# A change to a kernel

A Trainium2 kernel in Tile. Each change is traced through the code before it is run; then its result is given, and at the end why.

## The reference

~~~python
import math
import jax, jax.numpy as jnp
from jax import lax
import numpy as np
D_MODEL = 1024
BATCH = 1
SEQ = 1024
DEPTH = 2
N_A_LAYERS = DEPTH // 2
N_B_LAYERS = DEPTH - N_A_LAYERS
CONV_WIDTH = 31
N_HEADS = 16
N_KV_HEADS = 4
HEAD_DIM = 64
Q_PER_KV = N_HEADS // N_KV_HEADS
WINDOW = 128
BLOCK = 128
ROPE_DIM = HEAD_DIM // 4
ROPE_THETA = 500000.0
D_FF = 4 * D_MODEL
PLE_DIM = 256
DEEPNORM_ALPHA = (2 * DEPTH) ** 0.25
DEEPNORM_BETA = (8 * DEPTH) ** -0.25
LN_EPS = 1e-5
kernel_name = "yoco_conformer_swa_sink_deepnorm"
def layer_norm(x, g, b):
    xf = x.astype(jnp.float32)
    mu = jnp.mean(xf, axis=-1, keepdims=True)
    var = jnp.mean(jnp.square(xf - mu), axis=-1, keepdims=True)
    y = (xf - mu) * lax.rsqrt(var + LN_EPS)
    return (y * g.astype(jnp.float32) + b.astype(jnp.float32)).astype(x.dtype)
def rope_tables(seq_len):
    pos = jnp.arange(seq_len, dtype=jnp.float32)
    inv_freq = ROPE_THETA ** (-jnp.arange(0, ROPE_DIM, 2, dtype=jnp.float32) / ROPE_DIM)
    ang = pos[:, None] * inv_freq[None, :]
    return jnp.cos(ang)[:, None, :], jnp.sin(ang)[:, None, :]
def partial_rope(t, cos, sin):
    half = ROPE_DIM // 2
    x1 = t[..., :half].astype(jnp.float32)
    x2 = t[..., half:ROPE_DIM].astype(jnp.float32)
    rot = jnp.concatenate([x1 * cos - x2 * sin, x2 * cos + x1 * sin], axis=-1).astype(t.dtype)
    return jnp.concatenate([rot, t[..., ROPE_DIM:]], axis=-1)
def conformer_conv(x, w_in, b_in, w_dw, b_dw, ln_g, ln_b, w_out, b_out):
    h = x @ w_in + b_in
    a, gate = jnp.split(h, 2, axis=-1)
    h = a * jax.nn.sigmoid(gate)
    h = lax.conv_general_dilated(
        h, w_dw[:, None, :], window_strides=(1,), padding=[(CONV_WIDTH - 1, 0)],
        dimension_numbers=("NWC", "WIO", "NWC"), feature_group_count=D_MODEL) + b_dw
    h = jax.nn.silu(layer_norm(h, ln_g, ln_b))
    return h @ w_out + b_out
def shared_banded_kv(x, w_k, w_v, cos, sin):
    B, T, _ = x.shape
    nb = T // BLOCK
    k = partial_rope((x @ w_k).reshape(B, T, N_KV_HEADS, HEAD_DIM), cos, sin)
    v = (x @ w_v).reshape(B, T, N_KV_HEADS, HEAD_DIM)
    def band(t):
        tb = t.reshape(B, nb, BLOCK, N_KV_HEADS, HEAD_DIM)
        prev = jnp.pad(tb, ((0, 0), (1, 0), (0, 0), (0, 0), (0, 0)))[:, :-1]
        return jnp.concatenate([prev, tb], axis=2)
    return band(k), band(v)
def band_mask(nb):
    n = jnp.arange(nb)[:, None, None]
    a = jnp.arange(BLOCK)[None, :, None]
    s = jnp.arange(2 * BLOCK)[None, None, :]
    qpos = n * BLOCK + a
    kpos = (n - 1) * BLOCK + s
    rel = qpos - kpos
    return (kpos >= 0) & (rel >= 0) & (rel < WINDOW)
def swa_sink_attention(x, w_q, sinks, w_o, kk, vv, cos, sin):
    B, T, _ = x.shape
    nb = T // BLOCK
    q = partial_rope((x @ w_q).reshape(B, T, N_HEADS, HEAD_DIM), cos, sin)
    q = q.reshape(B, nb, BLOCK, N_KV_HEADS, Q_PER_KV, HEAD_DIM)
    scores = jnp.einsum("bnqkgd,bnskd->bnkgqs", q, kk,
                        preferred_element_type=jnp.float32) * (1.0 / math.sqrt(HEAD_DIM))
    mask = band_mask(nb)[None, :, None, None]
    scores = jnp.where(mask, scores, -jnp.inf)
    sink = sinks.astype(jnp.float32).reshape(1, 1, N_KV_HEADS, Q_PER_KV, 1, 1)
    lse = jnp.logaddexp(jax.nn.logsumexp(scores, axis=-1, keepdims=True), sink)
    probs = jnp.exp(scores - lse).astype(vv.dtype)
    out = jnp.einsum("bnkgqs,bnskd->bnqkgd", probs, vv)
    return out.reshape(B, T, N_HEADS * HEAD_DIM) @ w_o
def sq_relu_mlp(x, w_up, w_down):
    return jnp.square(jax.nn.relu(x @ w_up)) @ w_down
def setup_inputs(seed: int = 0) -> dict:
    key = jax.random.key(seed)
    ks = jax.random.split(key, 32)
    f32 = jnp.float32
    def nrm(k, shape, scale):
        return jax.random.normal(k, shape, f32) * scale
    def gain(k, shape):
        return 1.0 + 0.02 * jax.random.normal(k, shape, f32)
    D = D_MODEL
    HD = N_HEADS * HEAD_DIM
    KVD = N_KV_HEADS * HEAD_DIM
    return {
        "x": nrm(ks[0], (BATCH, SEQ, D), 1.0),
        "p": nrm(ks[1], (DEPTH, BATCH, SEQ, PLE_DIM), 1.0),
        "conv_w_in": nrm(ks[2], (N_A_LAYERS, D, 2 * D), D ** -0.5),
        "conv_b_in": nrm(ks[3], (N_A_LAYERS, 2 * D), 0.02),
        "conv_w_dw": nrm(ks[4], (N_A_LAYERS, CONV_WIDTH, D), CONV_WIDTH ** -0.5),
        "conv_b_dw": nrm(ks[5], (N_A_LAYERS, D), 0.02),
        "conv_ln_g": gain(ks[6], (N_A_LAYERS, D)),
        "conv_ln_b": nrm(ks[7], (N_A_LAYERS, D), 0.02),
        "conv_w_out": nrm(ks[8], (N_A_LAYERS, D, D), D ** -0.5 * DEEPNORM_BETA),
        "conv_b_out": nrm(ks[9], (N_A_LAYERS, D), 0.02),
        "kv_w_k": nrm(ks[10], (D, KVD), D ** -0.5),
        "kv_w_v": nrm(ks[11], (D, KVD), D ** -0.5),
        "attn_w_q": nrm(ks[12], (N_B_LAYERS, D, HD), D ** -0.5),
        "attn_sinks": nrm(ks[13], (N_B_LAYERS, N_HEADS), 0.5),
        "attn_w_o": nrm(ks[14], (N_B_LAYERS, HD, D), HD ** -0.5 * DEEPNORM_BETA),
        "mix_ln_g": gain(ks[15], (DEPTH, D)),
        "mix_ln_b": nrm(ks[16], (DEPTH, D), 0.02),
        "mlp_w_up": nrm(ks[17], (DEPTH, D, D_FF), D ** -0.5),
        "mlp_w_down": nrm(ks[18], (DEPTH, D_FF, D), D_FF ** -0.5 * DEEPNORM_BETA),
        "mlp_ln_g": gain(ks[19], (DEPTH, D)),
        "mlp_ln_b": nrm(ks[20], (DEPTH, D), 0.02),
        "ple_w_proj": nrm(ks[21], (DEPTH, PLE_DIM, D), PLE_DIM ** -0.5),
        "ple_w_gate": nrm(ks[22], (DEPTH, D, D), D ** -0.5),
    }
def reference(x, p, conv_w_in, conv_b_in, conv_w_dw, conv_b_dw, conv_ln_g, conv_ln_b,
              conv_w_out, conv_b_out, kv_w_k, kv_w_v, attn_w_q, attn_sinks, attn_w_o,
              mix_ln_g, mix_ln_b, mlp_w_up, mlp_w_down, mlp_ln_g, mlp_ln_b,
              ple_w_proj, ple_w_gate):
    T = x.shape[1]
    cos, sin = rope_tables(T)
    kk = vv = None
    for i in range(DEPTH):
        if i < N_A_LAYERS:
            y = conformer_conv(x, conv_w_in[i], conv_b_in[i], conv_w_dw[i], conv_b_dw[i],
                               conv_ln_g[i], conv_ln_b[i], conv_w_out[i], conv_b_out[i])
        else:
            if i == N_A_LAYERS:
                kk, vv = shared_banded_kv(x, kv_w_k, kv_w_v, cos, sin)
            j = i - N_A_LAYERS
            y = swa_sink_attention(x, attn_w_q[j], attn_sinks[j], attn_w_o[j], kk, vv, cos, sin)
        x = layer_norm(DEEPNORM_ALPHA * x + y, mix_ln_g[i], mix_ln_b[i])
        x = layer_norm(DEEPNORM_ALPHA * x + sq_relu_mlp(x, mlp_w_up[i], mlp_w_down[i]),
                       mlp_ln_g[i], mlp_ln_b[i])
        x = x + (p[i] @ ple_w_proj[i]) * jax.nn.sigmoid(x @ ple_w_gate[i])
    return x
_drawn_inputs = setup_inputs
def setup_inputs(seed=0):
    import zlib
    import numpy as np
    out = dict(_drawn_inputs(seed))
    spreads = {}
    factors = {'conv_b_in': 8.0,
     'conv_b_dw': 7.799,
     'conv_ln_g': 8.0,
     'conv_ln_b': 8.0,
     'conv_b_out': 4.578,
     'attn_sinks': 8.0}
    for name, (base, spread) in spreads.items():
        noise = np.random.default_rng([zlib.crc32(name.encode()), seed]).standard_normal(out[name].shape)
        drawn = base * np.exp(spread * noise) if base else spread * noise
        out[name] = __import__('jax').numpy.asarray(drawn.astype(out[name].dtype))
    for name, factor in factors.items():
        out[name] = (out[name] * factor).astype(out[name].dtype)
    return out
~~~

## The kernel

This version passes the check below. Parts that the changes do not touch are left out, as marked.

~~~python
import contextlib
import numpy as np
import concourse.bacc as _bacc
import concourse.bass as bass
import concourse.tile as tile
from concourse import mybir
from concourse.bass_utils import run_bass_kernel_spmd as _run
F32 = mybir.dt.float32
F32R = mybir.dt.float32r
AF = mybir.ActivationFunctionType
ALU = mybir.AluOpType
AXIS = mybir.AxisListType.X
P = 128
T = 1024
D = 1024
KB = D // P
NT = T // P
HT = 512
# ... lines 19 to 21 left out
ROPE = 16
# ... lines 23 to 25 left out
NFF = 4 * D // P
# ... lines 27 to 32 left out
EC = SHIFTS * P
# ... lines 34 to 42 left out
PLAIN = 2
# ... lines 44 to 46 left out
GATE_GROUPS = (
    (((0, 1, 2, 3), (4, 5, 6, 7)), ((0, 1, 2, 3), (4, 5, 6, 7))),
    (((0, 1, 2, 3), (4, 5, 6, 7)), ((0, 1, 2, 3), (4, 5), (6,), (7,))),
)
PAIRS = ((0, 1), (2, 3), (4, 5), (6, 7))
MIX_GROUPS = (
    (((0, 1, 2, 3), (4, 5, 6, 7)), PAIRS), (PAIRS, PAIRS),
# ... lines 54 to 60 stand in the diff
GATE_PLAIN = (0, 1, 2, 3), (0, 1, 2, 3)
MADE = (5, 6)
GATE_TAG = "t"
# ... lines 64 to 72 stand in the diff
URGENT = 200
PLAN = (
    {
        0: [("query", 0, 0, (1,))], 1: [("query", 0, 1, (1,))], 2: [("query", 0, 2, (1,))],
        3: [("query", 1, 0, (0,))], 4: [("query", 1, 1, (0,))], 5: [("query", 1, 2, (0,))],
        6: [("load",)], 7: [("query", 1, 0, (1,))],
    },
# ... lines 80 to 85 left out
LANDING = dict(scr=4000.0, qd=5000.0, kd=5000.0, ad=5500.0, zd=6500.0, wsum=5000.0, proj=4500.0, xsp=4000.0, hid=4500.0, gpart=4500.0)
# ... lines 87 to 101 left out
def _np_rearrange(a, pat, kw):
# ... lines 103 to 106 left out
    for g, n in zip(left, a.shape):
# ... lines 108 to 118 left out
    a = a.reshape(shape).transpose([names.index(k) for g in right for k in g])
    return a.reshape([int(np.prod([size[k] for k in g])) for g in right])
class Buf:
    def __init__(self, tag, shape, dtype, space):
# ... lines 123 to 126 left out
        self.end = 0.0
        self.cells = {}
class View:
# ... lines 130 to 134 left out
    def __getitem__(self, k):
        if not isinstance(k, tuple):
            k = (k,)
        p = self.parts
        if isinstance(k[0], slice):
# ... lines 140 to 180 left out
class Recorder:
    def __init__(self):
        self.ops = []
# ... lines 184 to 191 left out
    def slots(self, tag, names):
        self.tags[tag] = dict(free=[(0.0, n) for n in names], queue=[])
# ... lines 194 to 197 left out
        o.deps, o.outs, o.bufs, o.left, o.ready, o.end = {}, [], {}, 0, 0.0, 0.0
# ... lines 199 to 203 left out
    def tile(self, tag, shape, dtype=F32, space="SB"):
        b = Buf(tag, list(shape), dtype, space)
        o = self._op("alloc", "alloc", (), {})
        o.alloc = b
        b.maker = o
        return View(b, np.arange(int(np.prod(shape[1:]))).reshape(shape[1:]), shape[0])
# ... lines 210 to 245 left out
    def later(self, by):
        self.offset += by
        yield
        self.offset -= by
# ... lines 250 to 281 left out
    def schedule(self):
# ... lines 283 to 305 left out
        order = []
# ... lines 307 to 446 left out
class Emit:
# ... lines 448 to 456 left out
    def sb(self, tag, dt=F32, n=HT):
        return self.nc.tile(tag, (P, n), dt)
# ... lines 459 to 467 left out
    def prep(self, ap, blocks=None, gate=None):
        nc = self.nc
        raw = nc.tile("raw", (P, 1024), F32)
        wh = nc.tile("wh", (P, 1024), F32R)
        wl = nc.tile("wl", (P, 1024), F32R)
        if blocks:
            for j, kb in enumerate(blocks):
                cs = slice(j * 256, (j + 1) * 256)
# ... lines 476 to 508 left out
    def transpose4(self, srcs, slack=0.0):
# ... lines 510 to 517 left out
    def spot(self, q, t):
        sl = (slice(None), slice(4 * q, 4 * q + 4), slice(t * P, (t + 1) * P))
        return self.xTh[sl], self.xTl[sl]
# ... lines 521 to 528 left out
    def row_forms(self, xt, t):
        nc = self.nc
        tt, sub, add = nc.vector.tensor_tensor, ALU.subtract, ALU.add
# ... lines 532 to 548 left out
        s3 = self.sb("z")
        tt(out=s3, in0=r[0], in1=p0, op=sub)
        s2 = self.sb("z")
        tt(out=s2, in0=p1, in1=s3, op=sub)
# ... lines 553 to 555 left out
        tt(out=r[0], in0=s2, in1=r[0], op=add)
# ... lines 557 to 559 left out
        tt(out=r[1], in0=r[1], in1=s2, op=sub)
# ... lines 561 to 563 left out
        for n, at in ((3, t), (4, t - 4)):
# ... lines 565 to 603 left out
    def tok_group(self, tiles, us, last=False):
        pss = [self.ps() for t in tiles]
        for u, (wh, wl) in enumerate(us):
# ... lines 607 to 632 left out
    def load_xT(self, h, kb, queue):
        raw = self.xraw[kb, h] = self.sb("XA"[h])
# ... lines 635 to 637 left out
    def differences(self, k):
        tt = self.nc.vector.tensor_tensor
        b11, b12, b21, b22 = (self.xraw[kb, h] for kb in (k, k + 4) for h in range(2))
        tt(out=b12, in0=b12, in1=b11, op=ALU.subtract)
        tt(out=b22, in0=b22, in1=b12, op=ALU.subtract)
        tt(out=b11, in0=b22, in1=b11, op=ALU.subtract)
        tt(out=b21, in0=b21, in1=b22, op=ALU.subtract)
# ... lines 645 to 650 left out
            hi = self.sb("B", F32R)
# ... lines 652 to 655 left out
    def conv(self):
# ... lines 657 to 679 left out
                both = self.sb("zz", F32R, 2 * HT)
# ... lines 681 to 689 left out
        def conv_in(c):
            us = ws.get(2)
            for h in (0, 1) if c == 0 else (1, 0):
                pp = [self.ps() for s in range(2)]
                def part(s, kb):
                    wh, wl = us[kb // 4]
                    o = (kb % 4) * 256 + (1 - s) * P
                    tr = [(wh[:, o : o + P], wl[:, o : o + P], *self.xs(kb, h * HT, HT))]
                    self.mm3(pp[s], tr, kb == 0, kb == KB - 1)
# ... lines 699 to 718 left out
        def conv_seven(c):
            B = {
# ... lines 721 to 726 left out
            def part(ps, tag):
                v = self.sb(tag)
                nc.scalar.activation(v, ps, AF.Identity, bias=ba[:, c : c + 1], scale=1.0)
                return v
# ... lines 731 to 769 left out
        def taps(c):
            for jj in range(2):
                pss = [self.ps() for k in range(2)]
                for j in range(2):
# ... lines 774 to 781 left out
                    for k in range(2):
                        e = self.sb("E", F32R, EC)
                        if c == 7 or (c, jj) == (6, 1):
                            raw = self.sb("B", n=EC // 2)
                        elif k:
                            raw = spread[:, j * EC // 2 : (j + 1) * EC // 2]
                        else:
                            raw = self.sb("bo", n=EC // 2)
# ... lines 790 to 802 left out
                y = self.sb("A")
# ... lines 804 to 836 left out
        def reload(q, cols):
            for h in range(2):
                for f in range(PH):
                    k = h * PH + f
                    at = slice(q * HT + cols.start, q * HT + cols.stop)
# ... lines 842 to 879 left out
        last = None
# ... lines 881 to 884 left out
        ready = 4 * (PLAIN - 1)
        made = 0
        for n in range(32 + LAG):
# ... lines 888 to 902 left out
            if n == 30 + LAG:
                last = nc.ops[-1]
# ... lines 905 to 921 left out
        for h in range(2):
            conv_ln(h)
            done.append(self.xTl.buf.last)
        self.x = []
        for t in range(NT):
            xt = self.pair("BE"[t // 4])
            for q in range(2):
                with nc.after((last, done[0])[t // 4]):
# ... lines 930 to 936 left out
    def embed(self, i, cols, tag, tiles=None):
        for k in self.embed_tiles(i, cols, tag, tiles):
            pass
    def embed_tiles(self, i, cols, tag, tiles=None):
# ... lines 941 to 944 left out
        for n, (q, w) in enumerate(zip(cols, wk)):
            for t in tiles[n] if tiles else range(NT):
                ps = self.ps()
                tr = []
                for kb in range(2):
                    tk = slice(t * P, (t + 1) * P)
                    cs = slice(kb * HT, (kb + 1) * HT)
                    tr.append((pk[kb][0][:, tk], pk[kb][1][:, tk], w[0][:, cs], w[1][:, cs]))
# ... lines 953 to 960 left out
    def mix_out(self, i, w, gb, gate):
# ... lines 962 to 964 left out
        for cc in range(2):
            us = ws.get(4)
            for g in MIX_GROUPS[i][cc]:
                pss = self.tok_group(g, us, last=g is MIX_GROUPS[i][cc][-1])
                for ps, t in zip(pss, g):
# ... lines 970 to 973 left out
    def square(self, src, tag="t"):
# ... lines 975 to 977 left out
        sq = r if src.buf.space == bass.MemoryType.PSUM else src
        nc.scalar.activation(sq, r, AF.Square)
        return sq
    def store(self, i, f, what, src):
        o = f % 4 // 2 * HT
        self.nc.sync.dma_start(self.hid[i][f // 4, what][:, o : o + HT], src)
    def keep(self, i, f, c, new=True):
        nc = self.nc
        sub, add = ALU.subtract, ALU.add
        w = nc.tile("zz", (P, 1024), F32)
        s1, s2 = w[:, 0:HT], w[:, HT : 2 * HT]
        nc.vector.tensor_tensor(out=s1, in0=c[0, 1], in1=c[1, 1], op=add)
        self.store(i, f, "s1", s1)
        if new:
            self.store(i, f, (1, 1), c[1, 1])
        nc.vector.tensor_tensor(out=s2, in0=s1, in1=c[0, 0], op=sub)
        self.store(i, f, "s2", s2)
        s3, s4 = c[0, 1], c[1, 0] if not new else s1 if f >= NFF - 4 else self.sb("t")
        nc.vector.tensor_tensor(out=s3, in0=c[0, 0], in1=s3, op=sub)
        self.store(i, f, "s3", s3)
        if new:
            self.store(i, f, (0, 0), c[0, 0])
        nc.vector.tensor_tensor(out=s4, in0=c[1, 0], in1=s2, op=sub)
        self.store(i, f, "s4", s4)
        if new:
            self.store(i, f, (1, 0), c[1, 0])
    def head_forms(self, i, f):
        c = {}
        o = f % 4 // 2 * HT
        for k, tag in (((0, 1), "v"), ((1, 1), "z"), ((0, 0), "A"), ((1, 0), "z")):
            c[k] = self.sb(tag)
            self.nc.sync.dma_start(c[k], self.hid[i][0, k][:, o : o + HT])
# ... lines 1010 to 1028 stand in the diff
        b = {}
        for j, q, tag in ((0, 0, "v"), (0, 1, "A"), (1, 1, "z"), (1, 0, "z")):
            b[j, q] = self.sb(tag)
            cols = slice(k % 2 * HT, (k % 2 + 1) * HT)
            nc.sync.dma_start(b[j, q], self.d["w_gate"][1, q, 2 * j + k // 2][:, cols])
        b11, b12, b22, b21 = b.values()
        sub = ALU.subtract
        cols = slice(k * HT, (k + 1) * HT)
        nc.slack = LOADED
        hs = {}
        for n, out, x, y in ((1, b11, b12, b11), (3, b12, b22, b12), (2, b22, b22, b11), (4, b21, b21, b22)):
            nc.vector.tensor_tensor(out=out, in0=x, in1=y, op=sub)
            hs[n] = out
        for n in (3, 1, 4, 2):
# ... lines 1043 to 1045 left out
            nc.vector.tensor_tensor(out=lo, in0=hs[n], in1=hi.bitcast(F32), op=sub)
            nc.sync.dma_start(self.gpart[n, 1][:, cols], hs[n])
        nc.slack = 0.0
    def gate_plain(self, n, k):
        nc = self.nc
        q, j = ((0, 0), (0, 1), (1, 1))[n - 5]
        cols = slice(k * HT, (k + 1) * HT)
        v, hi = self.sb("A"), self.sb(GATE_TAG, F32R)
# ... lines 1054 to 1057 left out
        nc.sync.dma_start(self.gpart[n, 0][:, cols], hi.bitcast(F32))
        nc.sync.dma_start(self.gpart[n, 1][:, cols], v)
        nc.slack = 0.0
    def gate_made(self, n, u):
        nc = self.nc
        w = nc.tile("wh", (P, 1024), F32R), nc.tile("wl", (P, 1024), F32R)
        for k in range(2):
# ... lines 1065 to 1074 stand in the diff
        self.mm3(ps, [
            (wh[:, kb * P : (kb + 1) * P], wl[:, kb * P : (kb + 1) * P], *self.xs(kb, h * HT, HT)) for kb in range(KB)
        ])
        return self.square(ps)
    def pair_units(self, srcs):
        nc = self.nc
        raw, S = {}, {}
        L, R = slice(0, HT), slice(HT, 2 * HT)
        def slot(srcs, parts):
            wh = nc.tile("wh", (P, 1024), F32R)
            wl = nc.tile("wl", (P, 1024), F32R)
            for s, c in zip(srcs, parts):
                nc.scalar.copy(wh[:, c], s)
                nc.vector.tensor_tensor(out=wl[:, c], in0=s, in1=wh[:, c].bitcast(F32), op=ALU.subtract)
            return wh, wl
        def load(k):
            raw[k] = nc.tile("raw", (P, 1024), F32)
            nc.sync.dma_start(raw[k], srcs[k])
        def u0():
            load(0)
            wh = nc.tile("wh", (P, 1024), F32R)
            wl = nc.tile("wl", (P, 1024), F32R)
            nc.scalar.copy(wh, raw[0])
            nc.vector.tensor_tensor(out=wl, in0=raw[0], in1=wh.bitcast(F32), op=ALU.subtract)
            return wh, wl
        def u1():
            load(1)
            S[1], S[2] = self.sb("g"), self.sb("g")
            nc.vector.tensor_tensor(out=S[1], in0=raw[1][:, L], in1=raw[1][:, R], op=ALU.add)
            nc.vector.tensor_tensor(out=S[2], in0=S[1], in1=raw[0][:, L], op=ALU.subtract)
            return slot((S[2], S[1]), (L, R))
        def u2():
            S[3], S[4] = self.sb("g"), self.sb("g")
            nc.vector.tensor_tensor(out=S[3], in0=raw[0][:, L], in1=raw[1][:, L], op=ALU.subtract)
            nc.vector.tensor_tensor(out=S[4], in0=raw[0][:, R], in1=S[2], op=ALU.subtract)
            return slot((S[3], S[4]), (L, R))
        def u3():
            return slot((raw[1][:, R],), (L,))
        return [u0, u1, u2, u3]
    def half_product(self, u, half, B, ps=None):
        wh, wl = u
# ... lines 1116 to 1118 left out
        self.mm3(ps, [
            (wh[:, o + k * P : o + (k + 1) * P], wl[:, o + k * P : o + (k + 1) * P], *B[k]) for k in range(4)
        ], not more, True, more)
        return ps
    def token_forms(self, tags):
        nc = self.nc
        def quarter(k, h):
            return [x[:, k, h * HT : (h + 1) * HT] for x in (self.xTh, self.xTl)]
        def f(x):
            return x.bitcast(F32)
        def tt(a, b, op, out=None):
            o = self.sb("z") if out is None else out
            nc.vector.tensor_tensor(out=o, in0=a, in1=b, op=op)
            return o
        def two(tag):
            return self.pair(tag, F32R)
        forms = {j: [None] * 4 for j in range(1, 5)}
        raw = {}
        sub, add = ALU.subtract, ALU.add
        for k in range(4):
            b11, b12, b21, b22 = quarter(k, 0), quarter(k, 1), quarter(k + 4, 0), quarter(k + 4, 1)
            t1 = tt(f(b12[0]), f(b11[0]), sub)
            lo = tt(f(b12[1]), f(b11[1]), sub)
            tt(t1, lo, add, t1)
            t2 = tt(f(b22[0]), t1, sub)
            tt(t2, f(b22[1]), add, t2)
            for j, r in ((2, t2), (1, t1)):
                forms[j][k] = two(tags[j])
                self.split(r, *forms[j][k])
            raw[k] = t2
            t3 = tt(t2, f(b11[0]), sub)
            tt(t3, f(b11[1]), sub, t3)
            forms[3][k] = two(tags[3])
            self.split(t3, *forms[3][k])
            t4 = tt(f(b21[0]), t2, sub)
            tt(t4, f(b21[1]), add, t4)
            forms[4][k] = two(tags[4])
            self.split(t4, *forms[4][k])
        return forms
    def mlp(self, i):
        nc, d, ws = self.nc, self.d, self.ws
        tags, xtags = (dict(zip((2, 1, 3, 4), "XAEB")), "EB") if i == 0 else (dict(zip((2, 1, 3, 4), "XEAB")), "AB")
        first, pairs = list(range(HEAD[i])), list(range(HEAD[i], NFF, 2))
        ws.add(*[d["w_up"][i, f] for f in first])
        for f in pairs:
            ws.add(*self.pair_units([d["w_up"][i, f + k] for k in range(2)]))
        us = ws.get(len(first))
        for h in range(2):
            for f in first:
                self.store(i, f, (f % 2, h), self.up(f, h, us[f]))
        ws.done(len(first))
# ... lines 1170 to 1182 left out
        for m, f in enumerate(pairs):
# ... lines 1184 to 1199 left out
            prod(w34, 1, plain[1, 1], p)
            c12 = self.square(p, "z")
            prod(w, 0, T[4], r)
            ws.done(2)
            self.square(plus(c21, r), "z")
            with nc.later(DEFER if f == pairs[-1] else 0):
                self.keep(i, f, {(0, 0): c11, (0, 1): c12, (1, 0): c21, (1, 1): c22})
# ... lines 1207 to 1213 stand in the diff
            if m in GATE_SUMS[i]:
                self.gate_sums(GATE_SUMS[i].index(m) + i * len(GATE_SUMS[0]))
            if f == NFF - FIRST:
                ops = self.first_operands(i)
        self.x = []
# ... lines 1219 to 1225 stand in the diff
            self.down_seven(i, cs, None if n else ops, n == len(DOWN) - 1)
    def add_to(self, t, q, ps):
        xt = self.x[t][q]
        if (t, q) in self.begun:
            self.nc.vector.tensor_tensor(out=xt, in0=xt, in1=ps, op=ALU.add)
        else:
            self.begun.add((t, q))
            self.nc.scalar.copy(xt, ps)
    def form(self, src, tag=None, spot=None):
        hs = slice(0, HT), slice(HT, 2 * HT)
        if spot:
            a, h, j = spot
            rows, cols = slice(4 * a + 2 * j, 4 * a + 2 * j + 2), hs[h]
            self.split(src.rearrange("p (k t) -> p k t", k=2), self.xTh[:, rows, cols], self.xTl[:, rows, cols])
            return [(self.xTh[:, k, cols], self.xTl[:, k, cols]) for k in range(rows.start, rows.stop)]
        if tag:
            f = [self.pair(tag, F32R) for k in range(2)]
        else:
            j = self.turn % KB
            self.turn += 1
            f = [(self.xTh[:, j, c], self.xTl[:, j, c]) for c in hs]
        if isinstance(src, list) or tag:
            for k, c in enumerate(hs):
                self.split(src[k] if isinstance(src, list) else src[:, c], *f[k])
        else:
            self.split(src, self.xTh[:, j, :], self.xTl[:, j, :])
        return f
    def part(self, ps, A, B, t, start=True, stop=True, more=False):
        tk = slice(t * P, (t + 1) * P)
        self.mm3(ps, [(a[0][:, tk], a[1][:, tk], *b) for a, b in zip(A, B)], start, stop, more)
    def quarter(self, tag, ap):
# ... lines 1257 to 1345 stand in the diff
            ws.add(*[d["w_gate"][i, cc, u] for u in range(4)])
        for cc in range(2):
            us = ws.get(4)
            cs = slice(cc * HT, (cc + 1) * HT)
            for g in GATE_GROUPS[i][cc]:
                if i == 1 and cc == 1 and NT - 1 in g:
                    self.last_tile(us, cs)
                    break
                pss = self.tok_group(g, us)
                for ps, t in zip(pss, g):
                    xt = self.x[t][cc]
                    pr = self.sb("t")
                    nc.sync.dma_start(pr, self.proj[i][t][:, cs])
# ... lines 1359 to 1362 left out
                    if i == 1:
                        nc.sync.dma_start(d["out"][t * P : (t + 1) * P, cs], xt)
                    else:
                        h, f = t // PH, t % PH
                        nc.sync.dma_start(self.xsp[h][f : T // 2 : PH, cs], xt)
# ... lines 1368 to 1370 left out
    def ple_seven(self, i):
        nc, d, ws = self.nc, self.d, self.ws
        w = d["w_gate"][i]
        order = [[w[0, 0], w[0, 1]], [w[0, 2], w[0, 3]]]
        made = {n: [lambda n=n, u=u: self.gate_made(n, u) for u in range(2)] for n in range(1, 8)}
        order = [made[n] if n in MADE else [w[q, j], w[q, j + 1]] for n, q, j in ((5, 0, 0), (6, 0, 2))]
        order += [made[2], made[1], made[7] if 7 in MADE else [w[1, 2], w[1, 3]], made[3], made[4]]
        ws.add(*[u for p in order for u in p])
# ... lines 1379 to 1383 left out
        def part(ps, A, us, t, more=False, cols=slice(0, HT)):
            tr = []
            for k in range(4):
                o = k % 2 * HT
                ws_ = slice(o + cols.start, o + cols.stop)
                tr.append((*A[t][k], *[x[:, ws_] for x in us[k // 2]]))
            self.mm3(ps, tr, not more, True, more)
        def finish(t, q, src, cols=slice(0, HT)):
            n = cols.stop - cols.start
            at = slice(q * HT + cols.start, q * HT + cols.stop)
            pr = self.sb("t")[:, 0:n]
            nc.sync.dma_start(pr, self.proj[i][t][:, at])
            s = src if src.buf.space != bass.MemoryType.PSUM else self.sb("t")[:, 0:n]
# ... lines 1397 to 1400 left out
            nc.sync.dma_start(d["out"][t * P : (t + 1) * P, at], xt)
# ... lines 1402 to 1409 left out
        one = [self.ps() for t in range(4)]
        c11 = []
        for t in range(4):
            part(one[t], plain[0, 0], us, t)
            c11.append(copy(one[t], "t"))
            self.split(self.rows[t][1].rearrange("p (a b) -> p a b", a=4), *self.spot(0, t))
        ws.done(2)
        us = ws.get(2)
        for t in range(4):
            ps = self.ps()
            part(ps, plain[1, 0], us, t)
# ... lines 1421 to 1424 left out
        for t in range(4):
            part(one[t], F[2], us, t, True)
            c21.append(copy(one[t], "g"))
# ... lines 1428 to 1430 left out
        for t in range(4):
            part(one[t], F[1], us, t, True)
            c22.append(copy(one[t], "z"))
        ws.done(2)
        us = ws.get(2)
        for t in range(4):
            part(one[t], F[4], us, t, True)
            finish(t, 1, one[t])
        ws.done(2)
        us = ws.get(2)
        two = [self.ps() for t in range(5)]
        pieces = [(t, two[t], slice(0, HT)) for t in range(3)]
        pieces += [(3, two[3 + k][:, 0:256], slice(k * 256, (k + 1) * 256)) for k in range(2)]
        for t, ps, cols in pieces:
# ... lines 1445 to 1448 left out
        for t, ps, cols in pieces:
# ... lines 1450 to 1473 left out
    def part_rows(self, u, h):
        wh, wl = u
# ... lines 1476 to 1486 left out
    def keep_query_rows(self, pair, row, first, step, h):
        cols = slice(h * HT, (h + 1) * HT)
        end = first + (P - 1) * step + 1
# ... lines 1490 to 1494 left out
    def keep_key_rows(self, pair, parts, row, first, step, h):
        cols = slice(h * HT, (h + 1) * HT)
        n = parts.stop - parts.start
        end = first + (n - 1) * step + 1
# ... lines 1499 to 1505 left out
        pair = [self.sb("A", F32R) for k in range(2)]
        self.scaled_split(src, *pair)
        self.keep_query_rows(pair, row, first, step, h)
    def rope_queries(self, x1, x2, h):
        nc = self.nc
        cs, sn = (v[:, h * HT : (h + 1) * HT] for v in self.rt)
# ... lines 1512 to 1517 left out
    def keep_keys(self, k, ps, h):
        nc = self.nc
        hi, lo = (self.sb("A", F32R) for j in range(2))
# ... lines 1521 to 1525 left out
        cs, sn = (v[:, h * HT : (h + 1) * HT] for v in self.rt)
# ... lines 1527 to 1543 left out
        src = self.dram(self.qd, rows, tk, lambda a: a.rearrange("(h r) t -> r h t", r=P)[:, 4 * g : 4 * g + 4, tk], P)
# ... lines 1545 to 1550 left out
        src = self.dram(
            self.kd, (*range(5), *range(8, 13)), slice(lo, hi),
            lambda a: a.rearrange("(g r) (k t) -> r g k t", r=P, k=2)[:, g, :, lo:hi], P,
        )
# ... lines 1555 to 1569 left out
    def attention(self):
# ... lines 1571 to 1590 left out
        def rest(s, c, halves):
# ... lines 1592 to 1629 left out
        for gp in range(2):
            before = None
            for n in range(NT):
                tk = slice(n * P, (n + 1) * P)
                if gp and n % 2 == 0:
                    v = nc.tile("zz", (P, 1024), F32).rearrange("p (k t) -> p k t", k=4)
                    nc.sync.dma_start(v, self.ad.rearrange("p (k t) -> p k t", k=4)[:, :, n * P : (n + 2) * P])
                    for m in range(2):
                        to = slice((n + m) * P, (n + m + 1) * P)
# ... lines 1639 to 1676 left out
    def scores(self, n, g, q, keys):
# ... lines 1678 to 1682 left out
        for jj in range(2):
# ... lines 1684 to 1689 left out
            if n == 0:
                mask = self.mask.unsqueeze(1).to_broadcast([P, 2, P])
                nc.vector.tensor_tensor(out=dst, in0=ps[:, :, 0:P], in1=mask, op=ALU.add)
                continue
# ... lines 1694 to 1708 left out
    def values(self, s, n, gl, gp, before, vd):
        nc = self.nc
        pp = self.transpose4([s[:, h, 0:P] for h in range(4)])
        pT = [self.sb("A", F32R) for j in range(2)]
        self.split(pp, *pT)
        po = self.ps("pv")
        def v(x):
            return x[:, gl].rearrange("p s e -> p (s e)")
        tr = [(v((before or vd)[0]), p) for p in pT]
        if n:
            for p in pT:
                m = self.sb("A", F32R)
                nc.gpsimd.affine_select(
                    out=m, in_=p, pattern=[[0, 4], [1, P]], compare_op=ALU.is_ge, fill=0.0, base=0, channel_multiplier=-1
                )
                tr.append((v(vd[1]), m))
        for i, (l, r) in enumerate(tr):
            nc.tensor.matmul(po, l, r, start=i == 0, stop=i == len(tr) - 1)
        pv = po.rearrange("p (a e t) -> p a e t", a=2, e=2)
        if not gl:
            self.held = self.sb("t").rearrange("p (a t) -> p a t", a=4)
        s = self.held[:, 2 * gl : 2 * gl + 2]
        for e in range(2):
            r = slice(e * HD, (e + 1) * HD)
            nc.scalar.copy(s[r], pv[0:HD, :, e, :])
            nc.vector.tensor_tensor(out=s[r], in0=s[r], in1=pv[HD:P, :, e, :], op=ALU.add)
        if not gl:
            return
        tk = slice(n * P, (n + 1) * P)
        if gp:
            sl = (slice(None), slice(4, 8), tk)
            self.split(self.held, self.xTh[sl], self.xTl[sl])
            return
        nc.sync.dma_start(self.ad.rearrange("p (k t) -> p k t", k=4)[:, :, tk], self.held)
    def program(self):
        nc = self.nc
        for tag, n in SLOTS.items():
            nc.slots(tag, [f"{tag}{i}" for i in range(n)])
        for i in range(2):
            for t in range(NT):
                nc.slots(f"proj{i}_{t}", [f"proj{i}_{t}"])
        for h in range(2):
            nc.slots(f"xsp{h}", [f"xsp{h}"])
        for c in range(8):
            for j in range(2):
                nc.slots(f"scr{c}_{j}", [f"scr{c}_{j}"])
        self.proj = [[nc.tile(f"proj{i}_{t}", (P, D), F32, bass.MemoryType.DRAM) for t in range(NT)] for i in range(2)]
        self.xsp = [nc.tile(f"xsp{h}", (T // 2, D), F32, bass.MemoryType.DRAM) for h in range(2)]
        for i in range(2):
            for t in range(NT):
                nc.slots(f"mid{i}_{t}", [f"mid{i}_{t}"])
            for c in range(NC):
                for k in range(8):
                    nc.slots(f"hid{i}_{c}_{k}", [f"hid{i}_{c}_{k}"])
        for k in ("qd", "kd", "ad", "zd"):
            nc.slots(k, [k])
        self.qd = nc.tile("qd", (NH * P, T), F32, bass.MemoryType.DRAM)
        self.kd = nc.tile("kd", (4 * P, 2 * T), F32, bass.MemoryType.DRAM)
        self.ad = nc.tile("ad", (P, 4 * T), F32, bass.MemoryType.DRAM)
        self.mid = [[nc.tile(f"mid{i}_{t}", (P, D), F32, bass.MemoryType.DRAM) for t in range(NT)] for i in range(2)]
        forms = [(0, 0), (0, 1), (1, 0), (1, 1), "s1", "s2", "s3", "s4"]
        self.hid = [
            {
                (c, v): nc.tile(f"hid{i}_{c}_{k}", (P, 1024), F32, bass.MemoryType.DRAM)
                for c in range(NC) for k, v in enumerate(forms)
# ... lines 1774 to 1783 stand in the diff
        gate = {n: nc.tile(n, (P, 4 * HT), F32, bass.MemoryType.DRAM) for n in names}
        self.gpart = {(n, k): gate[f"gpart{n}_{k}"] for n in range(1, 8) for k in range(2)}
        self.ws = Stream(self)
        self.setup()
        self.conv()
        self.mlp(0)
        self.ple(0)
# ... lines 1791 to 1795 left out
    def run(self):
        tc = self.tc
        self.program()
        with (
            tc.tile_pool(name="sb", bufs=1) as sb,
            tc.tile_pool(name="psum", bufs=1, space=bass.MemoryType.PSUM) as pp,
            tc.tile_pool(name="dram", bufs=1, space=bass.MemoryType.DRAM) as dr,
        ):
            pools = {"SB": sb, "PSUM": pp, "DRAM": dr}
            count = [0]
            def make(b):
                count[0] += 1
                return pools[b.space].tile(b.shape, b.dtype, tag=b.slot, name=f"{b.slot}_{count[0]}")
            self.nc.issue(tc, make)
def layout(a):
# ... lines 1811 to 1820 left out
    r["xT"] = c(x[phased].T.reshape(KB, P, T))
# ... lines 1822 to 1856 left out
    def rows(w, heads, dims):
        w = w.reshape(KB, P, -1, HD)[:, :, heads][:, :, :, dims]
        return w.reshape(KB, P, -1).transpose(1, 0, 2)
# ... lines 1860 to 1862 left out
    rest = [slice(ROPE * k, ROPE * (k + 1)) for k in range(1, 4)]
    blocks = [rows(wq, every, e) for e in turned]
    blocks += [rows(wq, slice(8 * s, 8 * s + 8), e) for s in range(2) for e in rest]
    r["w_q"] = c(np.stack(blocks).reshape(8, P, 1024))
    keys = np.concatenate([rows(wk, every, e) for e in (*turned, *rest)], axis=2)
    r["w_k"] = c(keys.reshape(P, KB, 2, P).transpose(2, 0, 1, 3).reshape(2, P, 1024))
# ... lines 1869 to 1875 left out
    r["w_up"] = c(wu.reshape(2, KB, P, NFF, P).transpose(0, 3, 2, 1, 4).reshape(2, NFF, P, 1024))
# ... lines 1877 to 1891 left out
~~~

## The check

Each version is built for the chip and then run in the instruction-level simulator with its race detector on. The run must end, and the outputs must be finite and agree with the reference within bounds. A version can fail by a data race, a semaphore race, a deadlock, NaN or inf, wrong values, a read of memory that it has not written, or a refusal by the build. The simulator fills memory that was never written with NaN and refuses most reads of bytes that still belong to an earlier tile. Tile gives a tile its slot at its first write; tiles of one tag take their slots in the order in which the code first writes them, while other ready work may be reordered; a deadlock over slots is found when the kernel is built.

## Change 1, to the kernel above

~~~diff
--- before.py
+++ after.py
@@ -54,7 +54,7 @@
 )
 SLOTS = dict(raw=2, wh=WSLOTS, wl=WSLOTS, zz=1, A=9, B=8, X=8, E=4, bo=2, g=4, z=4, t=5, v=1, sm=16,
              ps=6, tr=2, sc=0, pv=0)
-LATE = 100
+LATE, NORM_STEP = 100, 150
 AHEAD = 300
 EARLIER = 8
 GATE_SUMS = (7, 9), (7, 9)
@@ -64,9 +64,10 @@
 EMBED_BY = 150
 HELD, HELD_BY = 6, 200
 HEAD = (4, 2)
-HEAD_FORMS, SUMS, FIRST, DEFER = 2, (4, 6), 8, 300
+HEAD_FORMS, SUMS, FIRST, DEFER = 2, (4, 5, 10, 11), 8, 300
 NC = 8
-DOWN = (0,), (1, 2), (3, 4), (5, 6), (7,)
+DOWN = (0, 1, 2), (3, 4), (5, 6, 7)
+SUMMED = (0, 7)
 GRAIN = 64
 WARM = 7
 EARLY = 2
@@ -1010,19 +1011,19 @@
         self.nc.slack = LOADED
         self.keep(i, f, c, False)
         self.nc.slack = 0.0
-    def down_sums(self, i, k):
+    def down_sums(self, i, c, k):
         nc = self.nc
         cols = slice(k * HT, (k + 1) * HT)
         b = {}
         for j, q, tag in ((0, 0, "v"), (0, 1, "A"), (1, 1, "z"), (1, 0, "z")):
             b[j, q] = self.sb(tag)
-            nc.sync.dma_start(b[j, q], self.d["w_down"][i, 0, j, q][:, cols])
+            nc.sync.dma_start(b[j, q], self.d["w_down"][i, c, j, q][:, cols])
         b11, b12, b22, b21 = b.values()
         sub = ALU.subtract
         nc.slack = LOADED
         for n, out, x, y in ((1, b11, b12, b11), (3, b12, b22, b12), (2, b22, b22, b11), (4, b21, b21, b22)):
             nc.vector.tensor_tensor(out=out, in0=x, in1=y, op=sub)
-            nc.sync.dma_start(self.wsum[i][n][:, cols], out)
+            nc.sync.dma_start(self.wsum[i, c, n][:, cols], out)
         nc.slack = 0.0
     def gate_sums(self, k):
         nc = self.nc
@@ -1065,10 +1066,13 @@
             nc.sync.dma_start(w[k].bitcast(F32), self.gpart[n, k][:, u * 1024 : (u + 1) * 1024])
         return w
     def first_operands(self, i):
-        return [[
-            self.form(self.quarter("zz", src), spot=(0, 1, j))
-            for j, src in enumerate((self.hid[i][0, (0, 0)], self.d["w_down"][i, 0, 0, 0]))
-        ]]
+        def at(h, tags, srcs):
+            return [self.form(self.quarter(tag, src), spot=(0, h, j)) for j, (tag, src) in enumerate(zip(tags, srcs))]
+        hid, w = self.hid[i], self.d["w_down"][i, 0]
+        return (
+            at(1, ("zz", "zz"), (hid[0, (0, 0)], w[0, 0])),
+            lambda: at(0, ("raw", "wl"), (hid[0, (1, 0)], w[1, 0])),
+        )
     def up(self, f, h, u):
         wh, wl = u
         ps = self.ps()
@@ -1207,7 +1211,8 @@
             if 0 <= m - HEAD_FORMS < len(first) // 2:
                 self.head_forms(i, first[2 * (m - HEAD_FORMS)])
             if m in SUMS:
-                self.down_sums(i, SUMS.index(m))
+                n = SUMS.index(m)
+                self.down_sums(i, SUMMED[n // 2], n % 2)
             if m in GATE_PLAIN[i]:
                 at = GATE_PLAIN[i].index(m) + i * len(GATE_PLAIN[0])
                 self.gate_plain(5 + at // 4, at % 4)
@@ -1219,7 +1224,7 @@
         for t in range(NT):
             self.x.append(self.pair(xtags[t // 4]))
         self.begun = set()
-        self.turn = 0
+        self.turn = KB // 2
         for k in range(3):
             nc.move("tr", "ps")
         for n, cs in enumerate(DOWN):
@@ -1257,89 +1262,102 @@
         v = self.nc.tile(tag, (P, 1024), F32)
         self.nc.sync.dma_start(v, ap)
         return v
-    def down_seven(self, i, cs, ready, end):
+    def down_seven(self, i, cs, begin, end):
         nc, d = self.nc, self.d
         sub = ALU.subtract
-        n = len(cs)
-        def A(tag, what):
-            return [self.quarter(tag, self.hid[i][c, what]) for c in cs]
-        def B(tag, j, q):
-            return [self.quarter(tag, d["w_down"][i, c, j, q]) for c in cs]
-        def S(k):
-            return [self.quarter("wl", self.wsum[i][k])]
-        def halves(tag):
-            return [[self.sb(tag), self.sb(tag)] for c in cs]
-        def tt(out, a, b, op):
-            for o, x, y in zip(out, a, b):
-                if not any(isinstance(v, list) for v in (o, x, y)):
-                    nc.vector.tensor_tensor(out=o, in0=x, in1=y, op=op)
-                    continue
-                o, x, y = (v if isinstance(v, list) else [v[:, 0:HT], v[:, HT : 2 * HT]] for v in (o, x, y))
-                for k in range(2):
-                    nc.vector.tensor_tensor(out=o[k], in0=x[k], in1=y[k], op=op)
+        made = [c for c in cs if (i, c, 1) in self.wsum]
+        rest = [c for c in cs if c not in made]
+        order = made + rest if begin else rest + made
+        def A(c, what, tag="wh"):
+            return self.quarter(tag, self.hid[i][c, what])
+        def B(c, j, q):
+            return self.quarter("wl", d["w_down"][i, c, j, q])
+        def S(c, k):
+            return self.quarter("wl", self.wsum[i, c, k])
+        def two(v):
+            return v if isinstance(v, list) else [v[:, 0:HT], v[:, HT : 2 * HT]]
+        def tt(out, a, b):
+            if not any(isinstance(v, list) for v in (out, a, b)):
+                nc.vector.tensor_tensor(out=out, in0=a, in1=b, op=sub)
+                return out
+            for o, x, y in zip(two(out), two(a), two(b)):
+                nc.vector.tensor_tensor(out=o, in0=x, in1=y, op=sub)
             return out
-        def spot(a, b, x, h):
-            return [[self.form(v, spot=(x, h, j)) for j, v in enumerate(p)] for p in zip(a, b)]
         def formed(a, b, own=False):
             tags = self.hid_tags if own else (None, None)
-            return [[self.form(v, t) for v, t in zip(p, tags)] for p in zip(a, b)]
+            return [self.form(v, t) for v, t in zip((a, b), tags)]
         def product(ops, to, bank=None, last=False):
             new = bank is None
             bank = [self.ps() for t in range(4)] if new else bank
             if last and to == [(0, 1)]:
                 for k in range(3):
                     nc.move("ps", "tr")
+            for k, ab in enumerate(ops):
+                for t in range(4):
+                    self.part(bank[t], *ab, t, new and k == 0, k == len(ops) - 1, not new)
             for t in range(4):
-                for k, ab in enumerate(ops):
-                    self.part(bank[t], *ab, t, new and k == 0, k == n - 1, not new)
                 for h, q in to:
                     self.add_to(t + 4 * h, q, bank[t])
             for t in range(4 if last else 0):
-                with nc.later(LATE if to == [(0, 1)] else 0):
+                with nc.later(LATE + NORM_STEP * t if to == [(0, 1)] else 0):
                     self.layer_norm(t + 4 * to[0][0], gb)
             return bank
         def residual(h, q):
-            for t in range(4 * h, 4 * h + 4):
+            for t in range(4 * h, 4 * h + 4) if begin else ():
                 nc.gpsimd.dma_start(self.x[t][q], self.mid[i][t][:, q * HT : (q + 1) * HT], accum_op=ALU.add)
-        if ready:
-            one = product(ready, [(0, 0)])
-            product(spot(A("wh", (1, 0)), B("wl", 1, 0), 0, 0), [(0, 0)])
-            residual(0, 0)
-            product(spot(A("wh", "s2"), S(2), 1, 0), [(1, 0)], one)
-            product(spot(A("wh", "s1"), S(1), 1, 1), [(1, 1)], one)
-            product(spot(A("wh", "s4"), B("wl", 1, 1), 0, 1), [(0, 1)], one)
-            residual(0, 1)
-            two = product(spot(A("wh", "s3"), S(3), 1, 0), [(1, 1)])
-            residual(1, 1)
-            product(spot(A("raw", (1, 1)), S(4), 1, 1), [(1, 0)], two)
-            residual(1, 0)
-            return
-        a11, b11 = A("wh", (0, 0)), B("wl", 0, 0)
-        one = product(formed(a11, b11), [(0, 0)])
-        product(formed(A("raw", (1, 0)), B("wl", 1, 0)), [(0, 0)])
-        b12 = B("wl", 0, 1)
-        b22 = halves("t")
-        for v, c in zip(b22, cs):
+        def each(f, own=False):
+            return [formed(*f(c), own) for c in order]
+        b11, b12, b22, t3 = {}, {}, {}, {}
+        t1, t2 = b11, b12
+        def first(c):
+            b11[c] = B(c, 0, 0)
+            return A(c, (0, 0)), b11[c]
+        def sums(c, n, t):
+            return S(c, n) if c in made else t[c]
+        ops = [begin[0]] if begin else []
+        ops += [formed(*first(c)) for c in order[len(ops):]]
+        one = product(ops, [(0, 0)])
+        if begin:
+            self.turn = KB // 2
+        ops = [begin[1]()] if begin else []
+        ops += [formed(A(c, (1, 0), "raw"), B(c, 1, 0)) for c in order[len(ops):]]
+        product(ops, [(0, 0)])
+        residual(0, 0)
+        s2 = {c: (A(c, "s2"), S(c, 2)) for c in order if begin and c in made}
+        for c in rest:
+            b12[c] = B(c, 0, 1)
+        for c in rest:
+            b22[c] = [self.sb("t"), self.sb("t")]
             for k in range(2):
-                nc.sync.dma_start(v[k], d["w_down"][i, c, 1, 1][:, k * HT : (k + 1) * HT])
-        t3 = tt(halves("g"), b22, b12, sub)
-        s2 = A("wh", "s2")
-        t1 = tt(b11, b12, b11, sub)
-        t2 = tt(b12, b22, t1, sub)
-        product(formed(s2, t2), [(1, 0)], one)
-        product(formed(A("wh", "s1"), t1), [(1, 1)], one)
-        s4 = A("wh", "s4")
+                nc.sync.dma_start(b22[c][k], d["w_down"][i, c, 1, 1][:, k * HT : (k + 1) * HT])
+        for c in rest:
+            t3[c] = [self.sb("z"), self.sb("z")]
+        s2.update({c: [A(c, "s2")] for c in order if c not in s2})
+        for c in rest:
+            tt(t3[c], b22[c], b12[c])
+            tt(b11[c], b12[c], b11[c])
+            tt(b12[c], b22[c], t1[c])
+        product([formed(*s2[c]) if len(s2[c]) > 1 else formed(*s2[c], sums(c, 2, t2)) for c in order], [(1, 0)], one)
+        product(each(lambda c: (A(c, "s1"), sums(c, 1, t1))), [(1, 1)], one)
+        s4 = [A(c, "s4") for c in order]
         self.seven = end and i == 1
         if self.seven:
             self.rows = [None] * 4
             self.rforms = {n: [None] * 4 for n in range(1, 5)}
         if end:
             gb = self.load_row("g", d["mlp_g"][i : i + 1]), self.load_row("g", d["mlp_b"][i : i + 1])
-        product(formed(s4, b22), [(0, 1)], one, last=end)
-        two = product(formed(A("wh", "s3"), t3, end), [(1, 1)])
-        a22, b21 = A("raw", (1, 1)), B("wl", 1, 0)
-        t4 = tt(b21, b21, t2, sub)
-        product(formed(a22, t4, end), [(1, 0)], two, end)
+        product([formed(a, b22[c] if c in b22 else B(c, 1, 1)) for a, c in zip(s4, order)], [(0, 1)], one, last=end)
+        residual(0, 1)
+        two_ = product(each(lambda c: (A(c, "s3"), sums(c, 3, t3)), end), [(1, 1)])
+        residual(1, 1)
+        def fourth(c):
+            a22 = A(c, (1, 1), "wh" if end else "raw")
+            if c in made:
+                return a22, S(c, 4)
+            b21 = B(c, 1, 0)
+            return a22, tt(b21, b21, t2[c])
+        product(each(fourth, end), [(1, 0)], two_, end)
+        residual(1, 0)
     def ple(self, i):
         nc, d, ws = self.nc, self.d, self.ws
         for cc in range(2):
@@ -1774,10 +1792,10 @@
             }
             for i in range(2)
         ]
-        for i in range(2):
-            for k in range(1, 5):
-                nc.slots(f"wsum{i}_{k}", [f"wsum{i}_{k}"])
-        self.wsum = [{k: nc.tile(f"wsum{i}_{k}", (P, 1024), F32, bass.MemoryType.DRAM) for k in range(1, 5)} for i in range(2)]
+        names = {(i, c, k): f"wsum{i}_{c}_{k}" for i in range(2) for c in SUMMED for k in range(1, 5)}
+        for n in names.values():
+            nc.slots(n, [n])
+        self.wsum = {k: nc.tile(n, (P, 1024), F32, bass.MemoryType.DRAM) for k, n in names.items()}
         names = [f"gpart{n}_{k}" for n in range(1, 8) for k in range(2)]
         for n in names:
             nc.slots(n, [n])
~~~

### Trace

1. The diff, in order.
 - `NORM_STEP` is a new constant. `SUMS` becomes four trip numbers, `DOWN` becomes three groups, and `SUMMED = (0, 7)` is new.
 - `down_sums` takes a chunk `c`. It reads `w_down[i, c, j, q]` and writes the DRAM tile `wsum[i, c, n]`.
 - `first_operands` returns the first operand pair plus a lambda for the second. Tags are zz, zz, raw and wl, into spots of `xTh`/`xTl`.
 - The `mlp` loop calls `down_sums` with chunk and half. `self.turn` starts at 4.
 - `down_seven` is rewritten: made and rest chunks, t3 moved from tag g to tag z, `product` with k outside t, residuals only under `begin`.
 - `program` allocates 16 `wsum` DRAM tiles with a slot each.

2. Who writes `wsum` before it is read? With `HEAD = (4, 2)` the pair loop has 14 trips for i=0 and 15 for i=1, so trips 4, 5, 10 and 11 all occur. Indices 0..3 give `SUMMED[n // 2]` = 0,0,7,7 and `n % 2` = 0,1,0,1. Both 512-column halves of chunks 0 and 7 are written for n=1..4 and both i. `made` tests `(i, c, 1) in self.wsum`, so only 0 and 7 read them. Names match the tags declared by `nc.slots(n, [n])`.

3. Do the stored sums match the algebra? `down_sums` stores 1 = b12-b11, 3 = b22-b12, 2 = b22-(1), 4 = b21-(2). For the rest chunks, t3 = b22-b12 is taken first, then b11 becomes b12-b11 (t1), then b12 becomes b22-t1 (t2), and `fourth` gives b21-t2. `t1, t2 = b11, b12` aliases the dictionaries, which agrees with these in-place writes. Pairings s2·t2, s1·t1, s4·b22, s3·t3, (1,1)·t4 equal those of the removed ready branch.

4. Operands in `xTh`. Group (0,1,2): `begin[0]` is spot (0,1,j), rows 0..3, columns 512..1023. Chunks 1 and 2 take turns 4..7, full rows 4..7. The turn is reset to 4; `begin[1]()` fills rows 0..3, columns 0..511, and chunks 1 and 2 take rows 4..7 again. The rewrites of rows 4..7 must wait for the first product's matmuls, which is an ordinary write after read on the same buffer. Then s2 uses turns 8..13 (rows 0..5) and s1 uses 14..19. At most six of eight rows serve one product, so no product overwrites its own operand.

5. Does the swapped loop break accumulation? In `product`, `new and k == 0` starts each of four separate banks once, and `k == len(ops) - 1` stops it. Interleaved t values touch different PSUM tiles; the Trainium skill's PSUM page says a clearing matmul acts on the bank that holds its output, so one bank's start leaves the others alone. Later calls with `bank=one` never start, so they add. Closed.

6. Slots of wl. The value of `WSLOTS` is left out. Group 1 holds b11[1], b11[2], S(0,2), b12[1], b12[2]. S(0,2) is first written before b12, and its split needs only A(0,"s2") and rows 0 and 1, freed by the first two products. It depends on no b12, so it can release its slot. For s1, S(0,1) follows four held tiles; b11[1] goes free through the form of s1 for chunk 1, in rows 0 and 1 after s2's first operand is consumed, without S(0,1). Four slots would already suffice, the number that the old two-chunk groups held (b11 and b12 twice).

7. Last group (5,6,7), rest [5,6] then made [7]. Its first product starts at turn 66, s2 at 78 (rows 6,7,0,1,2,3), s1 at 84. S(7,2) stands behind b11×2 and b12×2. Does freeing b11[5] need S(7,2)? The s1 form of chunk 5 goes to rows 4 and 5, last used by turns 76 and 77 of the second product. It does not. b11[7] is dropped once formed, since `sums` uses S for it.

8. Tags t and z. b22 takes four of t=5 until the s4 forms. t3 takes four of z=4 until the s3 forms. Both are allocated and filled without any later tile of the same tag. If the layer norms of half 0 ask for z, they queue behind t3; t3's release needs `A(c, "s3")` and the own tags, not the norms. `gb` keeps g to itself, with t3 gone from there. This does not close into a cycle.

9. Own forms in the last group. `formed(..., own)` with a tag allocates two pairs, on tag A or X four tiles a chunk, twelve for three chunks, where the old last group had four. Does a twelve-tile demand on a tag of about eight slots deadlock? The third chunk's tile waits for the first chunk's last reader. Chunk 5's matmuls over t=0..3 need no operand of chunk 7, so its slots go free without it. With k outermost they are also recorded before chunk 6's; with the old order, t=3 of the first chunk would have been recorded after t=0 of the last. Those matmuls need four banks: three move from ps to tr, leaving five of eight, and `one` returns its banks after the (0,1) additions. The line setting `hid_tags` is left out; even four slots admit one chunk at a time. This holds provided matmuls recorded later may go before a blocked allocation, which the stated slot rule and the recorder's queues allow.

10. Residuals. `begun` for (0,0), (0,1), (1,1), (1,0) is set by group 1's first copy before each accumulate DMA; later groups add after it on the same tile. The Trainium skill's DMA page ties float accumulation to GpSimd, and `nc.gpsimd.dma_start` is what issues it; its warning about other accesses to the same bytes is met by the tracked dependency on x. Groups 2 and 3 skip the residual, so it is added once.

11. Shapes and names. `two` splits 1024-wide tiles beside lists; `form` accepts lists with or without tag; `len(s2[c]) > 1` tells tuples from one-element lists. `gb` is assigned before the only `last=True` calls. `zz` twice in `first_operands` uses one slot in turn, as each split frees it.

12. Weighing. The riskiest access is the twelve own-form tiles of the last group on a limited tag, closed by chunk 5's matmuls needing no operand of chunk 7. Second is the pressure on wl, where each stalled load can be freed by a form that does not need it. No missing writer, wrong sum or bank misuse appears. The forecast is a pass, with leftover risk in slot deadlock through the hidden scheduler and `hid_tags`.

Verdict before the run: it passes the check (chance of passing: 81 in 100).

### Result

The version passed the check.

## Why change 1 passed

A near version gave wrong values:

~~~text
output 0 (1, 1024, 1024): relative error 8.919e-01 (under 2e-2 is asked for); farthest at (0, 219, 258): 4.51137638092041 for -2.508368968963623
~~~

From that version to this one:

~~~diff
--- before.py
+++ after.py
@@ -1318,4 +1318,6 @@
         ops += [formed(*first(c)) for c in order[len(ops):]]
         one = product(ops, [(0, 0)])
+        if begin:
+            self.turn = KB // 2
         ops = [begin[1]()] if begin else []
         ops += [formed(A(c, (1, 0), "raw"), B(c, 1, 0)) for c in order[len(ops):]]
~~~

The easiest place to break was the second product of the first group, `(0, 1, 2)`. Its chunk 0 operand comes from `begin[1]()`, which is `spot=(0, h, j)` with h=0: rows 0 to 3 of `xTh` and `xTl`, columns 0 to 511. Chunks 1 and 2 use `j = self.turn % KB`, one full row per operand, four turns. The first product takes turns 4 to 7. `if begin: self.turn = KB // 2` puts the second product back on rows 4 to 7.

The near version lacks that line. Its turns are 8 to 11, so rows 0 to 3. `ops` is built in full before `product` issues any matmul, so chunks 1 and 2 overwrite chunk 0's operand first: its A part then holds chunk 1's first halves, its B part chunk 2's. Every write is ordered, so no race appears and the values stay finite. The wrong sum goes into `[(0, 0)]`, in both layers, and later layers spread it. This fits the message's 8.919e-01; the message does not name the rows. The deciding rule, distinct rows per product, comes from the code.

In the old kernel group `(0,)` used only `spot` and returned before `formed`, so the two schemes never met.

On a chip. No chip run of this version is shown, and a pass in the simulator leaves that open.

The trace in hindsight. The forecast was right. Step 4 decided it: it lists the reset and the rows of both opening products.

Step 4 is false in "At most six of eight rows serve one product": the two opening products touch all eight, rows 0 to 3 in one column half and rows 4 to 7 in full. Safety there rests on the reset, not on spare rows. Step 12 ranked the own-form tiles and `wl` above this place.

Steps 6, 8 and 9 rest on left-out lines: `WSLOTS`, the layer norm's tags, `hid_tags` and the scheduler. In step 9, "leaving five of eight" also assumes unprinted moves, since the printed `tr=2` cannot give three banks. The pass settles those slot doubts for this build only.

To carry over. When a change mixes operands at fixed rows with operands placed by a rotating counter in one buffer, compute the counter's rows for each product and check that they miss the fixed rows until that product has read them.
